# A change to a kernel

A Trainium2 kernel in raw Bass. Each change is traced through the code before it is run; then its result is given, and at the end why.

## The inputs

From the reference program:

~~~python
D_MODEL = 1024
BATCH = 1
SEQ = 256
DEPTH = 1
ATTN_HEADS = 8
ATTN_HEAD_DIM = 64
ATTN_WIDTH = ATTN_HEADS * ATTN_HEAD_DIM
KV_RANK = 256
IDX_HEADS = 8
IDX_DIM = 64
TOPK_MAX = 256
ATTN_QBLOCK = 64
N_BUCKETS = 32
MAX_DISTANCE = 128
SSM_HEADS = 16
SSM_HEAD_DIM = 64
SSM_INNER = SSM_HEADS * SSM_HEAD_DIM
SSM_GROUPS = 2
SSM_STATE = 128
CONV_WIDTH = 4
CONV_CH = SSM_INNER + 2 * SSM_GROUPS * SSM_STATE
SSD_CHUNK = 128
N_EXPERTS = 32
TOP_K = 4
D_EXPERT = D_MODEL
SWIGLU_LIMIT = 7.0
SWIGLU_ALPHA = 1.702
MOE_BLOCK = 128
EPS = 1e-6
SPLIT_SIZES = (ATTN_WIDTH, KV_RANK, IDX_HEADS * IDX_DIM, IDX_DIM, IDX_HEADS, SSM_INNER, CONV_CH, SSM_HEADS, 2 * D_MODEL)
D_IN = sum(SPLIT_SIZES)
DEPTH_2 = 2
D_MIX = D_MODEL
ATTN_WIDTH_2 = D_MIX // 2
ATTN_HEADS_2 = ATTN_WIDTH_2 // ATTN_HEAD_DIM
DILATED_PATTERNS = ((128, 1), (512, 4), (2048, 16))
ROPE_THETA = 10000.0
MLSTM_WIDTH = D_MIX - ATTN_WIDTH_2
MLSTM_HEADS = 4
MLSTM_HEAD_DIM = MLSTM_WIDTH // MLSTM_HEADS
def setup_inputs(seed=0):
    out = dict(first_inputs(seed))
    for name, value in second_inputs(seed + 1).items():
        if name != "x":
            out[name + "_2"] = value
    return out
def setup_inputs(seed=0):
    import zlib
    import numpy as np
    out = dict(_drawn_inputs(seed))
    spreads = {}
    factors = {'kv_norm': 3.515,
     'q_norm': 8.0,
     'k_norm': 7.725,
     'idx_k_ln_w': 4.987,
     'idx_k_ln_b': 6.881,
     'd_skip': 11.408,
     'b_gu': 5.946,
     'b_dn': 5.345,
     'mlstm_conv_b_2': 3.071,
     'ffn_post_g_2': 3.568,
     'conv_b': 4.06,
     'b_router': 3.035,
     'mlstm_head_g_2': 2.694}
    for name, (base, spread) in spreads.items():
        noise = np.random.default_rng([zlib.crc32(name.encode()), seed]).standard_normal(out[name].shape)
        drawn = base * np.exp(spread * noise) if base else spread * noise
        out[name] = __import__('jax').numpy.asarray(drawn.astype(out[name].dtype))
    for name, factor in factors.items():
        out[name] = (out[name] * factor).astype(out[name].dtype)
    return out
~~~

## The kernel

This version passes the check below. Parts that the changes do not touch are left out, as marked.

~~~python
from contextlib import ExitStack
import math
import numpy as np
import concourse.bass as bass
from concourse import mybir
F32 = mybir.dt.float32
I32 = mybir.dt.int32
ACT = mybir.ActivationFunctionType
ALU = mybir.AluOpType
AX = mybir.AxisListType
P = 128
D = 1024
L = 256
KC = D // P
NT = L // P
# ... lines 16 to 19 left out
SH, SG, SN = 16, 2, 128
# ... lines 21 to 23 left out
E, TOP_K, DE = 32, 4, 1024
# ... lines 25 to 31 left out
FF = ((8 * D // 3 + 255) // 256) * 256
FC = FF // P
SLOT = 4096
SLOTS = 4
MOE_SLOTS = 8
TWINS = 2
BANKS = 8
FAR = -3.0e38
NEG = -1.0e30
C_Q, C_KV, C_QI, C_KI = 0, 512, 768, 1280
C_Z, C_XBC, C_DT, C_GATE = 1352, 2376, 3912, 3928
D_IN = C_GATE + 2 * D
class Layout:
    def __init__(self, parts):
        self.at, self.n = {}, 0
        for name, n in parts:
            self.at[name] = (self.n, n)
            self.n += n
# ... lines 50 to 56 stand in the diff
                 ("kv_norm", 2), ("q_norm", 1), ("k_norm", 1), ("ln_w", 1), ("ln_b", 1), ("ssm_norm", KC),
                 ("dt_bias", SH), ("a_log", SH), ("d_skip", SH), ("b_router", E), ("rel_bias", HEADS), ("eps", 1)])
PARAMS2 = Layout([("mix_pre", KC), ("ffn_pre", KC), ("conv_w", 8 * 5), ("conv_b", 8), ("head_g", MH),
                  ("ffn_w", 2 * FC * 3), ("ffn_b", 2 * FC), ("gate_b", 1)])
def constants():
    out = np.zeros((P, CONSTS.n), np.float32)
    def put(name, v):
        a, n = CONSTS.at[name]
        v = np.asarray(v, np.float32)
        out[:v.shape[0], a:a + n] = v.reshape(v.shape[0], n)
    i, j = np.arange(P)[:, None], np.arange(P)[None, :]
    put("ident", i == j)
# ... lines 69 to 74 stand in the diff
    put("causal", np.where(k <= q, 0.0, FAR))
    put("mlstm_mask", np.concatenate([np.where(j >= i, 0.0, NEG), np.zeros((P, P)), np.where(j <= i, 0.0, NEG)], axis=1))
    put("flip", i + j == P - 1)
# ... lines 78 to 91 left out
    pair = np.zeros((P, P))
# ... lines 93 to 97 left out
class Uses:
    def __init__(self, full, free, names, inc=1, base=None, twice=(), first=0):
        n = len(full)
        self.full, self.free, self.inc = full, free, inc
        self.base = list(base or [0] * n)
        self.at = {}
        self.per, self.fills_per, self.filled = [0] * n, [0] * n, {}
        for i, name in enumerate(names):
            assert name not in self.at, name
# ... lines 107 to 113 stand in the diff
    def _value(self, name, it):
        b, u = self.at[name]
        return it * self.per[b] + (self.base[b] + u)
    def empty(self, *name, it=0):
        return self.free[self.at[name][0]], self._value(name, it)
    def ready(self, *name, it=0):
        b = self.at[name][0]
        return self.full[b], it * (self.fills_per[b] * self.inc) + (self.base[b] + self.filled[name]) * self.inc
    def released(self, *name, it=0):
        return self.free[self.at[name][0]], self._value(name, it) + 1
    def fills(self, *name):
        return self.full[self.at[name][0]], self.inc
    def frees(self, *name):
        return self.free[self.at[name][0]], 1
    def after(self, passes=1):
        return [b + passes * p for b, p in zip(self.base, self.fills_per)]
class Steps:
    def __init__(self, eng, sem):
        self.eng, self.sem, self.n = eng, sem, 0
# ... lines 133 to 136 left out
    def restart(self):
# ... lines 138 to 146 stand in the diff
    u += [("dots", 1, g) for g in range(4)] + [("a", 5)] + [("kT", t) for t in range(NT)]
# ... lines 148 to 158 left out
    u += [("ya", 2), ("a", 11)] + [("yT", 1, j) for j in range(2)] + [("ya", 3), ("m", 11)]
    u += [("ys", p) for p in range(4)]
    u += [("x1", 0, 0), ("x1", 0, 1), ("x1", 1, 0), ("nT", 0, 0), ("nT", 0, 1), ("x1", 1, 1), ("nT", 1, 0), ("x1", 1, 2)]
    u += [("rl", 0), ("rl", 1), ("nT", 1, 1), ("nT", 1, 2)]
# ... lines 163 to 170 stand in the diff
    return s
WIN_LAST = [("q", 1), ("qi", 0), ("kw", 1), ("xbc", 1), ("xbc", 3), ("xbc", 5), ("z", 0, 1), ("z", 1, 1)]
# ... lines 173 to 175 left out
QUARTERS = 4
def pair_slots(u):
    return [("gu", u, q, e) for q in range(QUARTERS) for e in range(2)] + [("wd", u, half, e) for half in range(2) for e in range(2)]
PAIR_BANKS = [name for u in range(TWINS) for name in pair_banks(u)]
PAIR_SLOTS = [name for u in range(TWINS) for name in pair_slots(u)]
def layer_banks(l):
    tiles = range(NT)
    u = [("rT", l, j) for j in range(2)] if l == 0 else []
    u += [("aq", l, 0)] + ([("nT", l, 0, 0, j) for j in range(2)] if l == 0 else [])
    u += [("ak", l, 0)] + [("nT", l, 0, 1, j) for j in range(2)]
    u += [("gT", l), ("mqk", l, 0), ("gg", l), ("mqk", l, 1), ("bc", l), ("mqk", l, 2), ("nrT", l), ("mqk", l, 3), ("mt", l)]
    u += [("aq", l, 1), ("mb", l)] + [("rr", l, j) for j in range(4)] + [("ak", l, 1)]
    u += [("qT", l, 0), ("kT", l, 0)] + [("qk", l, i) for i in range(MH)] + [("mv", l, 0), ("qT", l, 1), ("kT", l, 1)]
    u += [("S", l, 0, g) for g in range(4)] + [("mv", l, 1)] + [("S", l, 1, g) for g in range(4)]
    u += [("av", l, 0)] + [("num", l, 0, j) for j in range(4)] + [("av", l, 1)] + [("num", l, 1, j) for j in range(4)]
    u += [("PT", l, 0, j) for j in range(4)] + [("mo", l, 0), ("O", l, 0), ("hT", l, 0)]
    u += [("PT", l, 1, j) for j in range(4)] + [("mo", l, 1), ("hT", l, 1), ("O", l, 1)]
    u += [("mix", l, t, j) for t in tiles for j in range(2)]
    u += [("nT", l, 1, 0, j) for j in range(2)] + [("up", l, 0), ("up", l, 1)] + [("nT", l, 1, 1, j) for j in range(2)]
    u += [("up", l, c) for c in range(2, FC)]
    u += [("down", l, t, j) for t in tiles for j in range(2)]
    if l + 1 < LAYERS:
        u += [("nT", l + 1, 0, 0, j) for j in range(2)]
    return u
# ... lines 200 to 209 left out
def lay_out(i):
# ... lines 211 to 215 left out
    b_ada = np.concatenate([col(i["b_ada"][0, 0:3 * D]), col_pairs(i["b_ada"][0, 3 * D:5 * D]), col(i["b_ada"][0, 5 * D:])], axis=1)
# ... lines 217 to 238 left out
class Arena:
    def __init__(self, ap, at=0):
        self.ap, self.at = ap, at
    def take(self, *dims):
        n = int(np.prod(dims))
        assert self.at + n <= self.ap.shape[1], (self.at, n, self.ap.shape)
        v = self.ap[:, self.at:self.at + n]
        self.at += n
        if len(dims) == 2:
            v = v.rearrange("p (a b) -> p a b", a=dims[0])
        if len(dims) == 3:
            v = v.rearrange("p (a b c) -> p a b c", a=dims[0], b=dims[1])
        return v
def matmul(pe, out, lhsT, rhs, first=True, last=True, **kw):
    return pe.matmul(out, lhsT, rhs, start=first, stop=last, **kw)
# ... lines 254 to 257 left out
class Memory:
    def __init__(self, nc, ctx):
# ... lines 260 to 265 left out
        self.consts, self.params = sb("consts_sb", CONSTS.n), sb("params_sb", PARAMS.n)
        self.mod, self.small, self.route = sb("mod_sb", 48), sb("small", 1024), sb("route", 512)
        self.flag = ctx.enter_context(nc.sbuf_tensor("flag", [P, 1], I32))
        self.work = sb("work", WORK)
# ... lines 270 to 275 left out
        self.psum = ctx.enter_context(nc.psum_tensor("psum", [P, BANKS, 512], F32))
    def K(self, name, rows=P):
        return CONSTS.of(self.consts, name, rows)
    def prm(self, name, rows=P):
        return PARAMS.of(self.params, name, rows)
# ... lines 281 to 283 left out
    def slot(self, i, *dims):
        n = int(np.prod(dims))
        ring, at = (self.ring, i * SLOT) if i < SLOTS else (self.work, WORK - (MOE_SLOTS - i) * SLOT)
        v = ring[:, at:at + n]
        return v.rearrange("p (a b) -> p a b", a=dims[0])
WORK = 26800
PAIRS_OF_HEADS = (0, 1, 4, 5)
class Experts:
    def __init__(self, mem, sem, tag):
# ... lines 293 to 298 left out
        self.down_bias_in = sem("bdn_in" + tag)
# ... lines 300 to 305 stand in the diff
        self.moved = sem("moved" + tag)
        self.step = sem("experts_step" + tag)
        self.mem = mem
        R = Arena(mem.route)
# ... lines 310 to 312 left out
        A = Arena(mem.work)
# ... lines 314 to 322 left out
        assert A.at <= WORK - (MOE_SLOTS - SLOTS) * SLOT
    def load(self, sp, io, S, slot, name, p):
        kind, u, part, e = name
# ... lines 326 to 331 stand in the diff
        sp.dma_start(dst, src.rearrange("a (p k) n -> p (a k) n", p=P)).then_inc(*S.fills(*name))
        sp.nop().then_inc(self.rest_in[part], 16)
    def load_by_halves(self, sp, io, S, slot, names, p, between=None):
        for m in range(2):
            for name in names:
                part, e = name[2:]
                src = io["w_dn"][bass.ds(2 * p + e, 1), part * 512:part * 512 + 512, :].rearrange("a (p m k) n -> m p (a k) n", p=P, m=2)
                sp.dma_start(slot(S.no(name), 4, 1024)[:, 2 * m:2 * m + 2], src[m])\
# ... lines 340 to 345 stand in the diff
            if kind == "gu" and part < QUARTERS - 1:
                return self.quarter_used, (it - turn) * 3 * TWINS + (3 * u + part + 1)
            if kind == "wd" and part == 0:
# ... lines 349 to 352 left out
        for i, name in enumerate(PAIR_SLOTS):
            if i < skip:
                continue
            if i < MOE_SLOTS + 2 and skip:
# ... lines 357 to 359 left out
                continue
            if name[3] == 0:
                earlier = i - MOE_SLOTS
                sp.wait_ge(*last_use(PAIR_SLOTS[earlier], it, int(earlier < 0)))
# ... lines 364 to 369 stand in the diff
        def earlier(name):
# ... lines 371 to 373 left out
        for c in range(4):
            n0 = DE * (c % 2) + 512 * (c // 2)
            pool.dma_start(self.b_gu[32 * c:32 * c + 2, :], io["b_gu"][bass.ds(2 * p, 2), n0:n0 + 512]).then_inc(self.bias_in, 16)
# ... lines 377 to 384 left out
    def pick(self, dve, e2, B=None, it=0, u=0):
# ... lines 386 to 402 left out
    def gather(self, pe, B, psum, pair, it=0, tag=(), banks=(0, 1)):
# ... lines 404 to 426 left out
    def take_gathered(self, act, B, psum, it=0, tag=(), banks=(0, 1)):
# ... lines 428 to 438 left out
    def products(self, pe, mem, B, S, it, u):
        psum, K = mem.psum, mem.K
        columns = (("g", u, 0), ("u", u, 0), ("g", u, 1), ("u", u, 1))
# ... lines 442 to 460 left out
        for q in range(QUARTERS):
            pe.wait_ge(self.rows_ready, it * 4 * TWINS + (4 * u + q + 1))
            ws = []
            for e in range(2):
                pe.wait_ge(*S.ready("gu", u, q, e, it=it))
                ws.append(mem.slot(S.no(("gu", u, q, e)), 2, 2048))
            if q < QUARTERS - 1:
                for k in range(2):
                    for c in range(4):
                        if q == 0 and k == 0:
                            pe.wait_ge(*B.empty(*columns[c], it=it))
# ... lines 472 to 474 left out
                ins.then_inc(self.quarter_used, 1)
# ... lines 476 to 485 stand in the diff
            for i in range(4):
                ins = pe.transpose(psum[:, B.no(("aT", u, half)), i * P:(i + 1) * P],
                                   self.act[:, half].rearrange("p (n k) -> p k n", k=4)[:, i], K("ident"))
# ... lines 489 to 498 left out
        for half in range(2):
# ... lines 500 to 518 left out
        for half in range(2):
# ... lines 520 to 538 left out
        for half in range(2):
# ... lines 540 to 552 left out
    def add_up(self, dve, B, psum, x, it, u):
        for j in range(2):
            dve.wait_ge(*B.ready("dn", u, j, it=it))
            dve.tensor_tensor(self.out[:, j], psum[:, B.no(("dn", u, j))], self.mem.gain[:, j * 512:(j + 1) * 512], ALU.mult)\
               .then_inc(*B.frees("dn", u, j))
        for t in range(NT):
            for j in range(2):
                dve.wait_ge(*B.ready("y", u, t, j, it=it))
                v = x[:, t, j * 512:(j + 1) * 512]
                dve.tensor_tensor(v, v, psum[:, B.no(("y", u, t, j))], ALU.add).then_inc(*B.frees("y", u, t, j))
        dve.wait_ge(*B.released("y", u, NT - 1, 1, it=it))
def first_block(nc, ctx, io, mem):
    sem = lambda n: ctx.enter_context(nc.semaphore(n))
    x, h, psum, mod, gain = mem.x, mem.h, mem.psum, mem.mod, mem.gain
    K, prm, slot = mem.K, mem.prm, mem.slot
    line_one = nc.dram_tensor("bias_line", [1, HEADS * 384], F32, kind="Internal").ap()
    line = nc.dram_tensor("bias_lines", [P, HEADS * 384], F32, kind="Internal").ap()
    bank_full = [sem(f"bank_full{b}") for b in range(BANKS)]
# ... lines 571 to 578 stand in the diff
    params_in = sem("params_in_1")
    small_in = sem("small_in")
    tables_in = sem("tables_in")
    act_step, dve_step = sem("act_step"), sem("dve_step")
    cond_ready = sem("cond_ready")
    ada_done, ada_in, ada_tail = sem("ada_done"), sem("ada_rows_in"), sem("ada_tail_in")
# ... lines 585 to 590 stand in the diff
    line_ready, line_out, bias_in = sem("line_ready"), sem("line_out"), sem("bias_in")
    relu_used = sem("relu_used")
# ... lines 593 to 605 left out
    A = Arena(mem.work)
# ... lines 607 to 611 left out
    acc = A.take(3, 512)
# ... lines 613 to 619 left out
    lg_at = A.at
    lg = A.take(HEADS, L)
    keep, score = A.take(NT, L), A.take(NT, L)
    pt_at = A.at
# ... lines 624 to 630 stand in the diff
    top = Arena(mem.work, pt_at + 1024).take(4, L)
    dta_spread = Arena(mem.work, pt_at + 2048).take(NT, P)
    A3 = Arena(mem.work, at)
# ... lines 634 to 644 left out
    SM = Arena(mem.small)
    cond, st, rs = SM.take(KC, 32), SM.take(64), SM.take(64)
    a1, a2 = SM.take(KC), SM.take(KC)
# ... lines 648 to 652 left out
    w_r, brow = SM.take(KC, E), SM.take(1, E)[:, 0]
# ... lines 654 to 656 left out
    ident, ones = K("ident"), K("ones")[:, 0:P]
    def feature_pairs(v):
        return v.rearrange("p (q n k) -> p q k n", q=2, k=2)
    def kpm(ap):
        return ap.rearrange("(k p) n -> p k n", p=P)
    def sync(sp):
        sp.dma_start(mem.params[:, :], io["params"]).then_inc(params_in, 16)
        early = CONSTS.at["ssd_mask"][0]
        sp.dma_start(mem.consts[:, 0:early], io["consts"][:, 0:early]).then_inc(small_in, 16)
        sp.dma_start(x, io["x"].rearrange("(t p) d -> p t d", p=P)).then_inc(x_in, 16)
        order = front_slots()
# ... lines 668 to 675 stand in the diff
        def load(src, *name):
            if order.index(name) >= SLOTS:
                sp.wait_ge(*slot_used(order[order.index(name) - SLOTS]))
            k, n = src.shape[0] // P, src.shape[1]
            sp.dma_start(slot(S.no(name), k, n), kpm(src)).then_inc(*S.fills(*name))
        win = [(C_Q, 512), (C_KV, 512), (C_QI + 256, 328)] + [(C_XBC + 512 * j, 512) for j in range(3)] + \
# ... lines 682 to 693 stand in the diff
                sp.wait_ge(*slot_used(order[order.index(name) - SLOTS]))
                dst = slot(S.no(name), KC, 328 + SH)
                sp.dma_start(dst[:, :, 0:328], kpm(io["w_in"][:, win[2][0]:win[2][0] + 328])).then_inc(*S.fills(*name))
# ... lines 697 to 706 stand in the diff
                load(io["w_in"][:, C_GATE + 512 * j:C_GATE + 512 * j + 512], *name)
            elif kind == "wo":
                load(io["w_attn_o"], *name)
            elif kind == "wso":
# ... lines 711 to 713 left out
        for name in PAIR_SLOTS[0:2]:
            sp.wait_ge(*slot_used(order[order.index(("wout", 0)) - 4 + SP.no(name)]))
# ... lines 716 to 721 left out
        for name in PAIR_SLOTS[6:MOE_SLOTS]:
            sp.wait_ge(*slot_used(("wout", SP.no(name))))
# ... lines 724 to 728 left out
        with sp.If(X.more_rounds(sp)):
# ... lines 730 to 732 left out
            sp.wait_ge(*BP.ready("dn", TWINS - 1, 1, it=ROUNDS * (PAIRS // TWINS) - 1))
        sp.wait_ge(*BP.ready("u", TWINS - 1, 1, it=PAIRS // TWINS - 1))
    def gpsimd(pool):
        pool.memset(cond, 0.0).then_inc(X.zeroed, 1)
        pool.memset(xbc[:, :, 0:3], 0.0).then_inc(X.zeroed, 1)
        pool.memset(dta_spread, 0.0).then_inc(X.zeroed, 1)
# ... lines 739 to 745 stand in the diff
        pool.wait_ge(line_out, 16)
# ... lines 747 to 752 left out
        for l in range(LAYERS):
            n = KC * 16
            pool.dma_start(mem.staged[:, l * PARAMS2.n:(l + 1) * PARAMS2.n], io["params2"][l]).then_inc(mem.staged_in, 16)
            pool.dma_start(mem.staged_gates[:, l * n:(l + 1) * n].rearrange("p (k n) -> p k n", k=KC),
                           kpm(io["w_in_2"][l, :, 3584:3600])).then_inc(mem.staged_in, 16)
# ... lines 758 to 762 left out
        with pool.If(X.more_rounds(pool)):
            with pool.Fori(1, ROUNDS) as r:
                with pool.Fori(0, PAIRS // TWINS) as i:
                    for u in range(TWINS):
                        X.load_biases(pool, io, BP, i * TWINS + u, r * (PAIRS // TWINS) + i, u)
    def tensor(pe, behind):
        pe.wait_ge(params_in, 16)
        pe.wait_ge(small_in, 16)
# ... lines 771 to 788 stand in the diff
            for k in range(KC):
# ... lines 790 to 819 stand in the diff
            return ins
        def by_feature(name, w, c0, rhs=h, kc=KC):
            pe.wait_ge(*B.empty(*name))
            for i in range(2):
                for k in range(kc):
                    ins = matmul(pe, bank(*name)[:, i * L:(i + 1) * L], w[:, k, c0 + i * P:c0 + (i + 1) * P], rhs[:, k],
                                 k == 0, k == kc - 1)
            ins.then_inc(*B.fills(*name))
        def wait_slot(*name):
            pe.wait_ge(*S.ready(*name))
            return slot(S.no(name), KC, 512)
        def transposes(name, blocks):
            pe.wait_ge(*B.empty(*name))
            for i, b in enumerate(blocks):
                ins = pe.transpose(bank(*name)[0:b.shape[1], i * P:(i + 1) * P], b, ident)
            ins.then_inc(*B.fills(*name))
        def first_transposes(i):
# ... lines 837 to 855 stand in the diff
        by_token(("kw",), w, 256, 72 + SH)
        pe.wait_ge(*B.empty("bvec"))
        pe.wait_ge(tables_in, 16)
        matmul(pe, bank("bvec")[0:HEADS, 0:384], prm("rel_bias", BUCKETS), K("bucket", BUCKETS)).then_inc(*B.fills("bvec"))
        def conv_inputs(j):
            w = wait_slot("win", 3 + j)
# ... lines 862 to 1048 left out
        def router(t, ks):
            if 0 in ks:
                pe.wait_ge(*B.empty("rl", t))
            for k in ks:
                if k % 2 == 0:
                    part = [j for j in range(3) if X1_COLS.get((t, j), (0, 0))[0] <= P * k < X1_COLS.get((t, j), (0, 0))[1]][0]
# ... lines 1055 to 1103 left out
    def scalar(act):
        step = Steps(act, act_step)
# ... lines 1106 to 1109 left out
        def take(out, in_, *name, func=ACT.Copy, **kw):
            act.wait_ge(*B.ready(*name))
            act.activation(out, in_, func, **kw).then_inc(*B.frees(*name))
        def bank(*name):
            return psum[:, B.no(name)]
# ... lines 1115 to 1123 left out
        def mean_root(t):
            act.activation(rms[:, t, 0:1], ms[:, t, 1:2], ACT.Sqrt, scale=1.0 / D, bias=ms[:, t, 0:1]).then_inc(var_ready, 1)
        def ada_rows(out, j):
            take(out, bank("a", j), "a", j)
            act.wait_ge(*B.released("a", j))
            act.nop().then_inc(ada_in, 1)
        step(act.activation(rms[:, 0, 0:1], prm("eps"), ACT.Sqrt))
        for t in range(NT):
            act.wait_ge(x_in, 16)
            for j in range(2):
                mean_squares(t, j, z[:, 0, 0:512])
# ... lines 1135 to 1143 stand in the diff
                act.activation(h[:, k], bank("xh", i)[:, c * L:(c + 1) * L], ACT.Identity, scale=a1[:, k:k + 1], bias=mod[:, k:k + 1])\
                    .then_inc(h1_ready[0], 1)
            act.wait_ge(h1_ready[0], i + 2)
            act.nop().then_inc(*B.frees("xh", i))
# ... lines 1148 to 1154 stand in the diff
            take(kw[:, t], bank("kw", t)[:, 0:72 + SH], "kw", t)
# ... lines 1156 to 1176 left out
        for j, dst in enumerate((k_tok, v_tok)):
# ... lines 1178 to 1186 left out
        step(act.activation(dt, dt, ACT.Exp, scale=-1.0))
# ... lines 1188 to 1300 left out
    def vector(dve):
        step = Steps(dve, dve_step)
        TS, TT, STT = dve.tensor_scalar, dve.tensor_tensor, dve.scalar_tensor_tensor
        def bank(*name):
            return psum[:, B.no(name)]
        def two(v, n=2):
            return v.rearrange("p (a b) -> p a b", a=n)
        def take(ins, *name):
            ins.then_inc(*B.frees(*name))
            dve.wait_ge(*B.released(*name))
# ... lines 1311 to 1329 left out
        for t in range(NT):
            dve.wait_ge(var_ready, t + 1)
# ... lines 1332 to 1346 stand in the diff
                TS(h[:, k], bank("xh", i)[:, c * L:(c + 1) * L], a1[:, k:k + 1], mod[:, k:k + 1], ALU.mult, ALU.add)\
                    .then_inc(h1_ready[1], 1)
            dve.wait_ge(h1_ready[1], i + 1)
            dve.nop().then_inc(*B.frees("xh", i))
        for t in range(NT):
            dve.wait_ge(*B.released("q", t))
# ... lines 1353 to 1359 stand in the diff
            dve.wait_ge(*B.released("kw", t))
            step(dve.tensor_reduce(cnt[:, t:t + 1], kw[:, t, 0:64], AX.X, ALU.add))
# ... lines 1362 to 1370 left out
        dve.wait_ge(*B.ready("bvec"))
        dve.tensor_copy(line_sb, bank("bvec")[0:HEADS, 0:384]).then_inc(*B.frees("bvec"))
        dve.wait_ge(*B.released("bvec"))
        dve.nop().then_inc(line_ready, 1)
        for t in range(NT):
            step(TT(dtv[:, t], kw[:, t, 72:72 + SH], prm("dt_bias"), ALU.add))
        signal(STT(out=dt, in0=dtv, scalar=-1.0, in1=dtv, op0=ALU.mult, op1=ALU.max), dt_abs, 1)
# ... lines 1378 to 1409 left out
            step(dve.tensor_tensor_scan(rank, K("ones")[:, 0:n], eq, 0.0, ALU.mult, ALU.add))
# ... lines 1411 to 1413 left out
        for t in range(NT):
# ... lines 1415 to 1430 left out
            causal = two(K("causal"))[:, t, 0:nk]
# ... lines 1432 to 1553 left out
        def norm(t):
# ... lines 1555 to 1614 left out
        dve.nop().then_inc(mem.x_ready, 1)
    return {"sync": sync, "gpsimd": gpsimd, "tensor": tensor, "scalar": scalar, "vector": vector}
def second_block(nc, ctx, io, mem, out):
    sem = lambda n: ctx.enter_context(nc.semaphore(n))
    x, h, psum = mem.x, mem.h, mem.psum
    K, slot = mem.K, mem.slot
    bank_full = [sem(f"bank_full_2_{b}") for b in range(BANKS)]
    bank_free = [sem(f"bank_free_2_{b}") for b in range(BANKS)]
# ... lines 1623 to 1629 stand in the diff
    post_in = [sem("mix_post_in"), sem("ffn_post_in")]
    down_used = sem("down_used")
# ... lines 1632 to 1641 left out
        sem(n) for n in ("tap_ready", "conv2_ready", "gelu_ready", "hid_ready"))
    out_done = sem("out_done")
    ident, ones, flip = K("ident"), K("ones")[:, 0:P], K("flip")
    eps = mem.prm("eps")
    def prm(l, name, rows=P):
        return PARAMS2.of(mem.staged[:, l * PARAMS2.n:(l + 1) * PARAMS2.n], name, rows)
# ... lines 1648 to 1650 left out
    A = Arena(mem.work)
# ... lines 1652 to 1658 left out
    lg_at = A.at
# ... lines 1660 to 1680 left out
    SM = Arena(mem.small)
# ... lines 1682 to 1689 left out
    def half(v, j):
        return v[:, j * 512:(j + 1) * 512]
# ... lines 1692 to 1695 left out
    def bank(*name):
        return psum[:, B.no(name)]
    kinds = ("mix", "down")
    def sync(sp):
        last = {}
# ... lines 1701 to 1709 left out
        for i, name in enumerate(slots):
            kind, l, j = name
# ... lines 1712 to 1715 left out
            if kind == "up":
                dst = slot(S.no(name), KC, 512)
                for part in range(2):
                    src = io["w_up_2"][l, :, part * FF + 256 * j:part * FF + 256 * j + 256]
                    sp.dma_start(dst[:, :, part * 256:part * 256 + 256], src.rearrange("(k p) n -> p k n", p=P)).then_inc(*S.fills(*name))
                continue
            if kind == "down":
                n = min(4, FC - 4 * j)
                src, dst = io["w_down_2"][l, 512 * j:512 * j + n * P, :], slot(S.no(name), n, D)
            else:
                w = io["w_in_2"] if kind == "win" else io["w_out_2"]
                src, dst = w[l, :, 512 * j:512 * j + 512], slot(S.no(name), KC, 512)
# ... lines 1728 to 1733 left out
    def gpsimd(pool):
        step = Steps(pool, pool_step)
# ... lines 1736 to 1739 left out
        def gain_rows(l, s):
            src = bass.AP(tensor=io["post"].tensor, offset=(2 * l + s) * D, ap=[[0, P], [1, D]])
# ... lines 1742 to 1762 left out
    def tensor(pe):
        def empty(*name):
            pe.wait_ge(*B.empty(*name))
        def evicted(*name):
            pe.wait_ge(*B.released(*name))
        def ready(*name):
            pe.wait_ge(*S.ready(*name))
            return slot(S.no(name), KC, 512)
# ... lines 1771 to 1790 left out
        def by_token(kind, l, t, j):
            w = ready("win", l, j)
            token_part((kind, l, t), t, w, range(KC))
        def by_feature(name, w, c0):
            empty(*name)
            for i in range(2):
                for k in range(KC):
                    ins = matmul(pe, bank(*name)[:, i * L:(i + 1) * L], w[:, k, c0 + i * P:c0 + (i + 1) * P], h[:, k],
                                 k == 0, k == KC - 1)
            ins.then_inc(*B.fills(*name))
# ... lines 1801 to 2042 left out
        step = Steps(act, act_step)
        def take(out_, in_, *name, func=ACT.Copy, **kw_):
            act.wait_ge(*B.ready(*name))
            act.activation(out_, in_, func, **kw_).then_inc(*B.frees(*name))
# ... lines 2047 to 2050 left out
        def squares(src, sq, n, j, done=None):
# ... lines 2052 to 2194 left out
    def vector(dve):
        step = Steps(dve, dve_step)
        TS, TT, STT = dve.tensor_scalar, dve.tensor_tensor, dve.scalar_tensor_tensor
        def filled(*name):
            dve.wait_ge(*B.ready(*name))
        def take(ins, *name):
            ins.then_inc(*B.frees(*name))
            dve.wait_ge(*B.released(*name))
# ... lines 2203 to 2256 left out
            step(dve.tensor_tensor_scan(nm_row[0:MH, 0], K("ones", MH), bank("nrT", l)[0:MH, 0:L], 0.0, ALU.mult, ALU.min))
            take(dve.tensor_tensor_scan(nm_row[0:MH, 1], K("ones", MH), bank("nrT", l)[0:MH, L:], 0.0, ALU.mult, ALU.min), "nrT", l)
# ... lines 2259 to 2392 left out
def program(nc, shapes):
    io = {name: nc.dram_tensor(name, shapes[name], F32, kind="ExternalInput").ap() for name in INPUTS}
    out = nc.dram_tensor("out", [L, D], F32, kind="ExternalOutput").ap()
    with ExitStack() as ctx:
        mem = Memory(nc, ctx)
        first = first_block(nc, ctx, io, mem)
# ... lines 2399 to 2427 left out
~~~

## The check

Each version is built for the chip and then run in the instruction-level simulator with its race detector on. The run must end, and the outputs must be finite and agree with the reference within bounds. A version can fail by a data race, a semaphore race, a deadlock, NaN or inf, wrong values, a read of memory that it has not written, or a refusal by the build. The simulator fills memory that was never written with NaN and refuses most reads of bytes that still belong to an earlier tile.

## Change 1, to the kernel above

~~~diff
--- before.py
+++ after.py
@@ -50,7 +50,7 @@
     def of(self, ap, name, rows=P):
         a, n = self.at[name]
         return ap[0:rows, a:a + n]
-CONSTS = Layout([("ident", P), ("tri_le", P), ("tri_ge", P), ("ones", 2 * P), ("ssd_mask", P), ("causal", NT * L),
+CONSTS = Layout([("ident", P), ("tri_le", P), ("tri_ge", P), ("ones", 2 * P), ("halves", 2), ("ssd_mask", P), ("causal", NT * L),
                  ("mlstm_mask", 3 * P), ("flip", P), ("log_count", NT * L), ("cos", NT * 32), ("sin", NT * 32),
                  ("bucket", 384), ("slot_no", CAP), ("pair_row", P), ("stack", 16)])
 PARAMS = Layout([("c", KC), ("norm_mix", KC), ("norm_ffn", KC), ("b_ada", 48), ("conv_w", NX * 4), ("conv_b", NX),
@@ -69,6 +69,7 @@
     put("tri_le", i <= j)
     put("tri_ge", i >= j)
     put("ones", np.ones((P, 2 * P)))
+    put("halves", i % 64 == 32 * np.arange(2)[None, :])
     put("ssd_mask", np.where(i <= j, 0.0, NEG))
     q = np.arange(L).reshape(NT, P).T[:, :, None]
     k = np.arange(L)[None, None, :]
@@ -107,7 +108,7 @@
             b = (first + i) % n
             self.at[name] = (b, self.per[b])
             self.per[b] += 1
-            self.fills_per[b] += 2 if name in twice else 1
+            self.fills_per[b] += twice.get(name, 1) if isinstance(twice, dict) else 2 if name in twice else 1
             self.filled[name] = self.fills_per[b]
     def no(self, name):
         return self.at[name][0]
@@ -138,9 +139,8 @@
         self.eng.sem_clear(self.sem)
         self.n = 0
 def front_banks():
-    u = [("xh", i) for i in range(4)] + [("a", 0), ("mod",)]
-    u += [("q", t) for t in range(NT)] + [("kv", t) for t in range(NT)]
-    u += [("qi", p) for p in range(2)] + [("kw", t) for t in range(NT)] + [("bvec",)]
+    u = [("xh", i) for i in range(4)] + [("a", 0), ("mod", 0)]
+    u += [("q", t) for t in range(NT)] + [("kv",), ("a", 1), ("qi", 1), ("kw", 0), ("mod", 1), ("qi", 0), ("kw", 1), ("bvec",)]
     u += [("xbc", 0), ("xbc", 1), ("a", 4), ("kvT",), ("qT", 0), ("qT", 1), ("kiT",), ("m", 4)]
     u += [("kv_up", s, t) for s in range(2) for t in range(NT)]
     u += [("dots", 0, g) for g in range(4)] + [("xbc", 2), ("xbc", 3)]
@@ -163,8 +163,8 @@
     u += [("cum", t) for t in range(NT)] + [("count",)] + [("hg", j) for j in range(2)]
     return u
 def front_slots():
-    s = [("ada", j) for j in range(4)]
-    s += [("win", 0), ("win", 1), ("win", 2), ("win", 3), ("ada", 4), ("wkv",), ("win", 4), ("ada", 5), ("win", 5)]
+    s = [("ada", 0), ("ada", 1), ("top",), ("ada", 2), ("ada", 3), ("bottom",)]
+    s += [("win", 2), ("win", 3), ("ada", 4), ("wkv",), ("win", 4), ("ada", 5), ("win", 5)]
     s += [("win", 6), ("ada", 6), ("gate", 0), ("win", 7), ("ada", 7), ("ada", 8), ("gate", 1), ("ada", 9), ("gate", 2)]
     s += [("gate", 3), ("ada", 10), ("wo",), ("ada", 11), ("wso", 0), ("wso", 1)]
     s += [("wout", 0), ("wout", 1)]
@@ -300,6 +300,7 @@
         self.down_half = sem("down_half" + tag)
         self.first_eighth = sem("first_eighth" + tag)
         self.rest_in = [sem("rest_in" + tag + str(half)) for half in range(2)]
+        self.quarter_rest = sem("quarter_rest" + tag)
         self.quarter_used = sem("quarter_used" + tag)
         self.zeroed = sem("zeroed" + tag)
         self.weights_in = sem("weights_in" + tag)
@@ -326,6 +327,8 @@
         if kind == "gu":
             src = io["w_gu"][bass.ds(2 * p + e, 1), part * 256:part * 256 + 256, :]
             sp.dma_start(slot(S.no(name), 2, 2048), src.rearrange("a (p k) n -> p (a k) n", p=P)).then_inc(*S.fills(*name))
+            if part == QUARTERS - 1:
+                sp.nop().then_inc(self.quarter_rest, 16)
             return
         dst = slot(S.no(name), 4, 1024)
         src = io["w_dn"][bass.ds(2 * p + e, 1), part * 512:part * 512 + 512, :]
@@ -340,6 +343,12 @@
                     .then_inc(*(S.fills(*name) if m == 0 else (self.rest_in[part], 16)))
             if m == 0 and between is not None:
                 sp.wait_ge(*between)
+    def load_last_quarter(self, sp, io, S, slot, names, p):
+        for k in range(2):
+            for name in names:
+                part, e = name[2:]
+                src = io["w_gu"][bass.ds(2 * p + e, 1), part * 256:part * 256 + 256, :].rearrange("a (p k) n -> k p (a n)", p=P)
+                sp.dma_start(slot(S.no(name), 2, 2048)[:, k], src[k]).then_inc(*(S.fills(*name) if k == 0 else (self.quarter_rest, 16)))
     def load_weights(self, sp, io, S, B, slot, pair, it, skip=0, last=False):
         def last_use(name, it, turn):
             kind, u, part, e = name
@@ -364,6 +373,10 @@
             if last and name[0:3] == ("wd", TWINS - 1, 1):
                 if name[3] == 0:
                     self.load_by_halves(sp, io, S, slot, PAIR_SLOTS[i:i + 2], pair + name[1])
+                continue
+            if last and name[0:3] == ("gu", TWINS - 1, QUARTERS - 1):
+                if name[3] == 0:
+                    self.load_last_quarter(sp, io, S, slot, PAIR_SLOTS[i:i + 2], pair + name[1])
                 continue
             self.load(sp, io, S, slot, name, pair + name[1])
     def load_biases(self, pool, io, B, p, it, u):
@@ -476,10 +489,13 @@
                 if q == 0:
                     weights_and_biases()
             else:
-                for c in range(4):
-                    for k in range(2):
+                for k in range(2):
+                    if k == 1:
+                        pe.wait_ge(self.quarter_rest, it * 32 * TWINS + 32 * (u + 1))
+                    for c in range(4):
                         ins = column(c, q, k, ws)
-                    ins.then_inc(*B.fills(*columns[c]))
+                        if k == 1:
+                            ins.then_inc(*B.fills(*columns[c]))
         def flip(half):
             pe.wait_ge(self.act_ready, it * 2 * TWINS + (2 * u + half + 1))
             pe.wait_ge(*B.empty("aT", u, half, it=it))
@@ -571,8 +587,8 @@
     bank_free = [sem(f"bank_free{b}") for b in range(BANKS)]
     slot_full = [sem(f"slot_full{b}") for b in range(MOE_SLOTS)]
     B = Uses(bank_full, bank_free, front_banks())
-    S = Uses(slot_full[0:SLOTS], slot_full[0:SLOTS], front_slots(), inc=16, twice=[("win", 2)])
-    BP = Uses(bank_full, bank_free, PAIR_BANKS, base=B.after())
+    S = Uses(slot_full[0:SLOTS], slot_full[0:SLOTS], front_slots(), inc=16, twice={("win", 2): 2, ("ada", 0): 4, ("ada", 2): 4, ("ada", 1): 2, ("ada", 3): 2})
+    BP = Uses(bank_full, bank_free, PAIR_BANKS, base=B.after(), first=1)
     SP = Uses(slot_full, slot_full, PAIR_SLOTS, inc=16, base=S.after() + [0] * (MOE_SLOTS - SLOTS), first=2)
     mem.experts_done = BP.ready("dn", TWINS - 1, 1, it=PAIRS // TWINS - 1)
     mem.x_part = lambda t, j: BP.released("y", TWINS - 1, t, j, it=PAIRS // TWINS - 1)
@@ -585,6 +601,7 @@
     mod_ready = sem("mod_ready")
     var_ready = sem("var_ready")
     rstd_ready = sem("rstd_ready")
+    q_in, top_used = sem("q_columns_in"), sem("top_used")
     h1_ready = [sem("h1_left"), sem("h1_right")]
     router_in = sem("router_in")
     tok_ready = sem("tok_ready")
@@ -624,7 +641,7 @@
     pt = A.take(16, P)
     A2 = Arena(mem.work, lg_at)
     kvl, ki2, kvT, kw = A2.take(NT, 256), A2.take(NT, P), A2.take(2, L), A2.take(NT, 72 + SH)
-    acc_first = Arena(mem.work, lg_at).take(1, 512)[:, 0]
+    first_rows = (Arena(mem.work, lg_at).take(1, 512)[:, 0], acc[:, 0])
     xh = sig.rearrange("p k t -> p (k t)")[:, 0:NT * D].rearrange("p (t d) -> p t d", t=NT)
     tmp = Arena(mem.work, pt_at).take(2, 512)
     relu = Arena(mem.work, pt_at).take(2, 2, L)
@@ -668,8 +685,10 @@
         def slot_used(name):
             kind, j = name[0], name[-1]
             if kind == "ada":
-                return ada_done, j + 1
-            return B.ready(*{"win": WIN_LAST[j] if kind == "win" else None, "wkv": ("kv_up", 1, 1), "wo": ("ya", 3),
+                return (ada_done, j // 2 + 1) if j in (0, 2) else B.ready("a", j // 2 if j < 4 else j)
+            if kind == "top":
+                return top_used, 1
+            return B.ready(*{"bottom": ("qi", 0),"win": WIN_LAST[j] if kind == "win" else None, "wkv": ("kv_up", 1, 1), "wo": ("ya", 3),
                              "gate": ("ga", 1 + 2 * j) if kind == "gate" else None,
                              "wso": ("ys", 1 + 2 * j) if kind == "wso" else None,
                              "wout": ("x1", 1, 2 * j) if kind == "wout" else None}[kind])
@@ -682,12 +701,29 @@
               [(C_Z + 512 * j, 512) for j in range(2)]
         for name in front_slots():
             kind, j = name[0], name[-1]
-            if kind == "ada" and j < 3:
-                load(io["w_ada"][256 * j:256 * j + 256, 0:2 * D], *name)
-            elif name == ("ada", 3):
-                dst = slot(S.no(name), 2, 2 * D)
-                for k, arrived in enumerate((S.fills(*name), (ada_tail, 16))):
-                    sp.dma_start(dst[:, k], io["w_ada"][768 + k * P:768 + (k + 1) * P, 0:2 * D]).then_inc(*arrived)
+            if kind == "ada" and j < 4:
+                if j > 1:
+                    sp.wait_ge(*slot_used(order[order.index(name) - SLOTS])) if order.index(name) >= SLOTS else None
+                part, r0 = j // 2, 512 * (j % 2)
+                dst = slot(S.no(name), 4, 2 * 512).rearrange("p k (s n) -> p k s n", s=2)
+                src = io["w_ada"][r0:r0 + 512, 0:2 * D].rearrange("(k p) (s h n) -> h p k s n", p=P, s=2, h=2)[part]
+                if j % 2 == 0:
+                    for k in range(4):
+                        sp.dma_start(dst[:, k], src[:, k]).then_inc(*S.fills(*name))
+                else:
+                    for k in range(4):
+                        sp.dma_start(dst[:, k], src[:, k]).then_inc(*(S.fills(*name) if k < 2 else (ada_tail, 16)))
+            elif kind in ("top", "bottom"):
+                if kind == "bottom":
+                    sp.wait_ge(*slot_used(order[order.index(name) - SLOTS]))
+                r0 = 512 * (kind == "bottom")
+                dst, src = slot(S.no(name), 4, 1024), kpm(io["w_in"][r0:r0 + 512, 0:1024])
+                sp.dma_start(dst[:, :, 0:512], src[:, :, 0:512]).then_inc(q_in, 16)
+                sp.dma_start(dst[:, :, 512:], src[:, :, 512:]).then_inc(*S.fills(*name))
+                if kind == "bottom":
+                    sp.dma_start(mem.consts[:, early:], io["consts"][:, early:]).then_inc(tables_in, 16)
+                    sp.dma_start(w_r.rearrange("p (q k) n -> p q (k n)", k=2),
+                                 io["w_router"].rearrange("(q p k) n -> p q (k n)", p=P, k=2)).then_inc(router_in, 16)
             elif kind == "ada":
                 load(io["w_ada"][:, 512 * j:512 * j + 512], *name)
             elif name == ("win", 2):
@@ -697,10 +733,6 @@
                 sp.dma_start(dst[:, :, 328:], kpm(io["w_in"][:, C_DT:C_DT + SH])).then_inc(*S.fills(*name))
             elif kind == "win":
                 load(io["w_in"][:, win[j][0]:win[j][0] + win[j][1]], *name)
-                if j == 1:
-                    sp.dma_start(mem.consts[:, early:], io["consts"][:, early:]).then_inc(tables_in, 16)
-                    sp.dma_start(w_r.rearrange("p (q k) n -> p q (k n)", k=2),
-                                 io["w_router"].rearrange("(q p k) n -> p q (k n)", p=P, k=2)).then_inc(router_in, 16)
             elif kind == "wkv":
                 load(io["w_kv_up"], *name)
             elif kind == "gate":
@@ -739,7 +771,7 @@
         def bias_rows(part):
             src = bass.AP(tensor=io["b_ada"].tensor, offset=part * D, ap=[[0, P], [1, D]])
             pool.dma_start(gain, src).then_inc(gain_in, 16)
-        pool.wait_ge(*S.ready("win", 0))
+        pool.wait_ge(*S.ready("bottom"))
         bias_rows(2)
         pool.wait_ge(line_ready, 1)
         pool.dma_start(line_one.rearrange("a (h n) -> (a h) n", h=HEADS), line_sb).then_inc(line_out, 16)
@@ -771,18 +803,19 @@
         def bank(*name):
             return psum[:, B.no(name)]
         def ada_first(j):
+            part, r = divmod(j, 2)
             pe.wait_ge(*S.ready("ada", j))
-            w = slot(S.no(("ada", j)), 2, 2 * D)
-            if j == 0:
-                pe.wait_ge(*B.empty("a", 0))
-            for k in range(2):
-                if (j, k) == (3, 1):
-                    first_transposes(3)
-                    pe.wait_ge(ada_tail, 16)
-                for g in range(4):
-                    ins = matmul(pe, bank("a", 0)[32 * g:32 * g + 32], cond[:, 2 * j + k], w[:, k, 512 * g:512 * g + 512],
-                                 (j, k) == (0, 0), (j, k) == (3, 1))
-            ins.then_inc(ada_done, 1)
+            w = slot(S.no(("ada", j)), 8, 512)
+            if r == 0:
+                pe.wait_ge(*B.empty("a", part))
+            for k in range(4):
+                if (r, k) == (1, 2):
+                    pe.wait_ge(ada_tail, 32 * (part + 1))
+                for s in range(2):
+                    g = 2 * (k % 2) + s
+                    ins = matmul(pe, bank("a", part)[32 * g:32 * g + 32], cond[:, 4 * r + k], w[:, 2 * k + s],
+                                 r == 0 and k < 2, r == 1 and k >= 2)
+            ins.then_inc(*(B.fills("a", part) if r else (ada_done, 1)))
         def ada(j):
             w = wait_slot("ada", j)
             pe.wait_ge(*B.empty("a", j))
@@ -790,30 +823,26 @@
                 g = k % 4
                 ins = matmul(pe, bank("a", j)[32 * g:32 * g + 32], cond[:, k], w[:, k], k < 4, k >= 4)
             ins.then_inc(*B.fills("a", j))
-            pe.wait_ge(*B.ready("a", j))
-            pe.nop().then_inc(ada_done, 1)
-        def sum_first():
-            pe.wait_ge(ada_in, 1)
-            pe.wait_ge(*B.empty("mod"))
+        def sum_first(part):
+            pe.wait_ge(ada_in, part + 1)
+            pe.wait_ge(*B.empty("mod", part))
             for i in range(4):
-                ins = matmul(pe, bank("mod")[:, 4 * i:4 * i + 4], acc_first[:, i * P:(i + 1) * P], ident[:, 0:P:32])
-            ins.then_inc(*B.fills("mod"))
+                ins = matmul(pe, bank("mod", part)[:, 2 * i:2 * i + 2], first_rows[part][:, i * P:(i + 1) * P], K("halves"))
+            ins.then_inc(*B.fills("mod", part))
         def sum_mod(j):
-            pe.wait_ge(ada_in, j - 2)
+            pe.wait_ge(ada_in, j - 1)
             pe.wait_ge(*B.empty("m", j))
             for i in range(4):
                 ins = matmul(pe, bank("m", j)[:, i:i + 1], feature_pairs(acc[:, j % 3])[:, i // 2, i % 2], ones[:, 0:1])
             ins.then_inc(*B.fills("m", j))
         def mod_rows(j):
-            pe.wait_ge(ada_in, j - 2)
+            pe.wait_ge(ada_in, j - 1)
             pe.wait_ge(*B.empty("m", j))
             matmul(pe, bank("m", j), ones, acc[:, j % 3]).then_inc(*B.fills("m", j))
         def by_token(name, w, c0, n, lhs=h, kc=KC):
             for t in range(NT):
                 pe.wait_ge(*B.empty(*name, t))
                 for k in range(kc):
-                    if name == ("q",) and t == 0:
-                        pe.wait_ge(h1_ready[k // 2 % 2], 2 * (k // 4) + k % 2 + 1)
                     ins = matmul(pe, bank(*name, t)[:, 0:n], lhs[:, k, t * P:(t + 1) * P], w[:, k, c0:c0 + n],
                                  k == 0, k == kc - 1)
                 ins.then_inc(*B.fills(*name, t))
@@ -837,19 +866,56 @@
             pe.wait_ge((x1n_left, x1n_right)[i // 2], NT)
             transposes(("xh", i), [xh[:, t, k * P:(k + 1) * P] for k in (2 * i, 2 * i + 1) for t in range(NT)])
         pe.wait_ge(cond_ready, 1)
-        for j in range(2):
-            ada_first(j)
-            first_transposes(j)
+        def q_part(part):
+            w = slot(S.no(("bottom" if part else "top",)), 4, 1024)
+            pe.wait_ge(q_in, 16 * (part + 1))
+            for t in range(NT):
+                if part == 0:
+                    pe.wait_ge(*B.empty("q", t))
+                for k in range(4):
+                    if t == 0:
+                        pe.wait_ge(h1_ready[k // 2], 2 * part + k % 2 + 1)
+                    ins = matmul(pe, bank("q", t), h[:, 4 * part + k, t * P:(t + 1) * P], w[:, k, 0:512], (part, k) == (0, 0), (part, k) == (1, 3))
+                if part == 1:
+                    ins.then_inc(*B.fills("q", t))
+        def kv_part(part):
+            pe.wait_ge(*S.ready("bottom" if part else "top"))
+            w = slot(S.no(("bottom" if part else "top",)), 4, 1024)
+            if part == 0:
+                pe.wait_ge(*B.empty("kv"))
+            for t in range(NT):
+                for k in range(4):
+                    ins = pe.matmul(bank("kv")[:, t * 256:(t + 1) * 256], h[:, 4 * part + k, t * P:(t + 1) * P], w[:, k, 512:768],
+                                    start=(part, t, k) == (0, 0, 0), stop=(part, k) == (1, 3), skip_group_check=True)
+            if part == 1:
+                ins.then_inc(*B.fills("kv"))
+        def qi_part(part, i):
+            w = slot(S.no(("bottom" if part else "top",)), 4, 1024)
+            if (part, i) == (0, 0):
+                pe.wait_ge(*B.empty("qi", 0))
+            for k in range(4):
+                ins = pe.matmul(bank("qi", 0)[:, i * L:(i + 1) * L], w[:, k, 768 + i * P:768 + (i + 1) * P], h[:, 4 * part + k],
+                                start=(part, i, k) == (0, 0, 0), stop=(part, k) == (1, 3), skip_group_check=True)
+            if i == 1:
+                ins.then_inc(*(B.fills("qi", 0) if part else (top_used, 1)))
+        first_transposes(0)
+        first_transposes(1)
+        ada_first(0)
+        first_transposes(2)
+        first_transposes(3)
+        ada_first(1)
+        sum_first(0)
+        q_part(0)
         ada_first(2)
-        first_transposes(2)
+        kv_part(0)
         ada_first(3)
-        pe.wait_ge(ada_done, 4)
-        pe.nop().then_inc(*B.fills("a", 0))
-        sum_first()
-        by_token(("q",), wait_slot("win", 0), 0, 512)
-        w = wait_slot("win", 1)
-        by_token(("kv",), w, 0, 256)
-        by_feature(("qi", 0), w, 256)
+        qi_part(0, 0)
+        sum_first(1)
+        qi_part(0, 1)
+        q_part(1)
+        kv_part(1)
+        for i in range(2):
+            qi_part(1, i)
         pe.wait_ge(*S.ready("win", 2))
         w = slot(S.no(("win", 2)), KC, 328 + SH)
         by_feature(("qi", 1), w, 0)
@@ -1135,9 +1201,9 @@
             mean_root(t)
             act.wait_ge(rstd_ready, t + 1)
             act.activation(xh[:, t, 0:512], x[:, t, 0:512], ACT.Copy, scale=rms[:, t, 1:2]).then_inc(x1n_left, 1)
-        ada_rows(acc_first, 0)
-        act.wait_ge(mod_ready, 1)
-        for i in (0, 2):
+        for part, i in ((0, 0), (1, 2)):
+            ada_rows(first_rows[part], part)
+            act.wait_ge(mod_ready, part + 1)
             act.wait_ge(*B.ready("xh", i))
             for c in range(2):
                 k = 2 * i + c
@@ -1148,7 +1214,9 @@
         for t in range(NT):
             take(q_tok[:, t], bank("q", t), "q", t)
         for t in range(NT):
-            take(kvl[:, t], bank("kv", t)[:, 0:256], "kv", t)
+            act.wait_ge(*B.ready("kv"))
+            ins = act.activation(kvl[:, t], bank("kv")[:, t * 256:(t + 1) * 256], ACT.Copy)
+        ins.then_inc(*B.frees("kv"))
         take(qiT[:, 0:2], two(bank("qi", 0)), "qi", 0)
         take(qiT[:, 2:4], two(bank("qi", 1)), "qi", 1)
         for t in range(NT):
@@ -1332,15 +1400,15 @@
             signal(dve.reciprocal(rms[:, t, 1:2], rms[:, t, 0:1]), rstd_ready, t + 1)
             TS(xh[:, t, 512:], x[:, t, 512:], rms[:, t, 1:2], None, ALU.mult).then_inc(x1n_right, 1)
         dve.wait_ge(params_in, 16)
-        dve.wait_ge(*B.ready("mod"))
-        by_chunk = lambda v: v.rearrange("p (a b) -> p a b", a=4)
-        take(TT(by_chunk(mod[:, 0:16]), bank("mod")[:, 0:16].rearrange("p (b a) -> p a b", a=4), by_chunk(prm("b_ada")[:, 0:16]),
-                ALU.add), "mod")
         def scale_columns(a, norm, base):
-            step(STT(out=a, in0=mod[:, base:base + KC], scalar=1.0, in1=norm, op0=ALU.add, op1=ALU.mult))
-        scale_columns(a1, prm("norm_mix"), 8)
-        dve.nop().then_inc(mod_ready, 1)
-        for i in (1, 3):
+            step(STT(out=a, in0=mod[:, base:base + a.shape[1]], scalar=1.0, in1=norm, op0=ALU.add, op1=ALU.mult))
+        for part, i in ((0, 1), (1, 3)):
+            half = lambda v: v[:, 0:2 * KC].rearrange("p (s h n) -> p s h n", s=2, h=2)[:, :, part]
+            cols = slice(4 * part, 4 * part + 4)
+            dve.wait_ge(*B.ready("mod", part))
+            take(TT(half(mod), bank("mod", part)[:, 0:8].rearrange("p (n s) -> p s n", s=2), half(prm("b_ada")), ALU.add), "mod", part)
+            scale_columns(a1[:, cols], prm("norm_mix")[:, cols], 8 + 4 * part)
+            dve.nop().then_inc(mod_ready, 1)
             dve.wait_ge(*B.ready("xh", i))
             for c in range(2):
                 k = 2 * i + c
@@ -1353,7 +1421,7 @@
             step(TT(tmp[:, 0], q_tok[:, t], q_tok[:, t], ALU.mult))
             step(dve.tensor_reduce(st[:, 8 * t:8 * t + 8], two(tmp[:, 0], 8), AX.X, ALU.add))
         for t in range(NT):
-            dve.wait_ge(*B.released("kv", t))
+            dve.wait_ge(*B.released("kv"))
             step(TT(tmp[:, 0, 0:256], kvl[:, t], kvl[:, t], ALU.mult))
             step(dve.tensor_reduce(st[:, 16 + t:17 + t], tmp[:, 0, 0:256], AX.X, ALU.add))
         for t in range(NT):
@@ -1623,7 +1691,7 @@
     slot_full = [sem(f"slot_full_2_{b}") for b in range(SLOTS)]
     LL = range(LAYERS)
     slots = [name for l in LL for name in layer_slots(l)]
-    B = Uses(bank_full, bank_free, [name for l in LL for name in layer_banks(l)], first=BANKS - 1)
+    B = Uses(bank_full, bank_free, [name for l in LL for name in layer_banks(l)])
     S = Uses(slot_full, slot_full, slots, inc=16, twice=[("up", l, j) for l in LL for j in range(FC // 2)], first=2)
     act_step, dve_step, pool_step = sem("act_step_2"), sem("dve_step_2"), sem("pool_step_2")
     pads_ready = sem("pads_ready")
~~~

### Trace

1. Hunks in diff order.
- CONSTS gains "halves" (2 columns) before ssd_mask; `constants()` fills it.
- `Uses` accepts a dict of fill counts.
- front_banks: "kv" becomes one bank; ("a",1) is added and "mod" becomes two banks.
- front_slots: "top" and "bottom" replace win 0 and win 1.
- Experts: new semaphore quarter_rest, new load_last_quarter, and the q=3 loop runs k outermost.
- S and BP arguments change; q_in and top_used are new; first_rows replaces acc_first.
- SP: slot_used and the load loop change; the tables and router DMAs move behind "bottom".
- Pool waits for "bottom".
- PE: ada_first, sum_first, q_part, kv_part and qi_part; ada_in offsets change.
- ACT and DVE: two-part modulation and a shared kv eviction.
- Second block: first=0.

2. Constants. `i % 64 == 32 * np.arange(2)` gives column 0 ones at rows 0 and 64, and column 1 ones at rows 32 and 96. `early` is the start of ssd_mask, so "halves" arrives under small_in, which PE waits for. Growth is 8 bytes per partition.

3. Banks. The front list to bvec had 15 names and now has 16. By bank: 0 xh0, kv, xbc0; 1 xh1, a1, xbc1; 2 xh2, qi1, a4; 3 xh3, kw0, kvT; 4 a0, mod1, qT0; 5 mod0, qi0, qT1; 6 q0, kw1, kiT; 7 q1, bvec, m4. Every later name moves by one bank, and BP first=1 and second-block first 7→0 move with it.

4. Does PE deadlock? Its order is xh0, xh1, ada_first(0), xh2, xh3, ada_first(1), mod0, q_part(0), ada_first(2), and so on. ada_first(2) needs xh1 freed, which DVE does in part 0. kv_part(0) needs xh0, freed by ACT in part 0. qi_part(0,0) needs mod0, freed by DVE's take. sum_first(1) needs a0, freed by ACT's take, and ada_in 2, which follows ada_first(3). q_part(1) needs h1_ready 3 and 4, raised by i=2 on ACT and i=3 on DVE. No cycle appears.

5. Modulation arithmetic. For j=1 (part 0, r=1), k=2, s=1: g=1, cond chunk 6, w index 5. The DMA placed rows 512+256.., columns 1024+0.. there. Each quadrant g gets one start (r=0, k<2) and sums four products. sum_first yields column 2i+s; DVE reads it as (n s) into mod column 8s+4·part+n, matching `half(prm("b_ada"))`. scale_columns uses base 8+4·part with four columns. The values are right.

6. Shared-bank groups. kv starts only at (0,0,0); t=1 lands on cleared bits and overwrites, then accumulates. The Trainium skill's PSUM page gives this as a valid idiom for disjoint columns. qi 0 works the same way: i=1 finds its bits clear. sum_first(1) in between writes bank 4, not bank 5.

7. ACT's kv eviction: only the t=1 activation raises the free semaphore, while DVE reads kvl[:,0]. The ScalarE queue is strict FIFO, and the increment sits on an engine instruction issued after the t=0 one. The printed pages state FIFO order, so this carries only a little residual risk.

8. acc[:,0] as first_rows[1]: its next writer is ada 6 on ACT, which waits for ("a",6). PE fills that after its sum_first(1) read, in order. Closed.

9. Slots: ada0 0, ada1 1, top 2, ada2 3, ada3 0, bottom 1, win2 2, win3 3, ada4 0, wkv 1. bottom waits for B.ready("a",0), win2 for top_used, win3 for ada_done 2, ada4 for B.ready("a",1), wkv for ("qi",0). Each follows the last PE read of its slot. The slot semaphores are safe: ada3 adds to slot_full 0 only after PE passed ready at 64.

10. Does ada_tail have that protection? SP issues ada1 with `(S.fills(*name) if k < 2 else (ada_tail, 16))`, so ada1's k=2 and k=3 DMAs raise it. ada3's k=2 and k=3 DMAs raise it too. PE in ada_first(1) waits `pe.wait_ge(ada_tail, 32 * (part + 1))`, that is 32. ada3 (order index 4) is issued after slot_used(("ada",0)) = (ada_done, 1). That increment comes from the last matmul of ada_first(0), which needs only ada0's slot_full.

11. Is there another path that orders ada1's tail before ada3's issue? SP waits for nothing else between them: ada1, top and ada2 carry no wait, since their indices are below SLOTS. PE reaches the 32 wait only in ada_first(1), after ada_done 1. So ada3's 16+16 can be in flight together with ada1's 16+16, and the value 32 can be formed from ada1's k=2 and ada3's k=2. The Trainium skill's DMA page says completion is not FIFO per issuing engine, and that two in-flight DMAs sharing one semaphore can satisfy a wait early. This wait can therefore be met by the wrong increments, and PE could then read w for k=3 before it lands.

12. q_in has the same shape. top's q half raises it by 16 and bottom's by 16; PE waits for 16 in q_part(0). bottom is issued after B.ready("a",0), which ada_first(1) completes. Nothing in that chain waits for top's DMA; PE's q_in wait comes later, after sum_first(0). So bottom's increments can meet the 16.

13. quarter_rest, by contrast: ordinary loads raise it by SP nops, 32 per u, and those ahead of the `X.more_rounds` branch are all earlier in SP order than the last DMAs. Without the loads under `X.more_rounds`, the final wait equals the whole total, so it cannot be met early. Whether the front loads of slots 6 and 7 go through `load` is left out. In the q=3 loop fills are raised at k=1 for each column, one per bank; the four columns use separate banks and start/stop follow the unseen `column`.

14. Weighing. Arithmetic, banks, slots and deadlock close. What stays open is the pair of DMA semaphores shared by two transfers with an intermediate wait: ada_tail at 32, met first, then q_in at 16. In a simulator that completes one queue in order, the values would be right, so wrong data is unlikely to be seen first. A check of semaphore increments against waits should object at ada_tail. A data-race report on the slot bytes is the secondary form of the same fault. The forecast is a semaphore race, with some chance that the detector accepts same-queue DMA order.

Verdict before the run: it fails with a semaphore race (chance of passing: 30 in 100).

### Result

The version failed with a semaphore race.

~~~text
SemaphoreRace: SP (I-72) increments semaphore 134:ada_tail_in from 32 to 48 and is not ordered after PE (I-1170)'s wait for it >= 32, which can be met by SP (I-61) (incremented it to 16), SP (I-62) (incremented it to 32) and also by SP (I-62) (incremented it to 32) and this update: on hardware the wait may pass after either.
~~~

## Trying a fix

Steps 10 and 11 found this: PE's I-1170 is `ada_first(1)`'s wait for 32, I-61 and I-62 are ada1's tail DMAs, and I-72 is ada3's first. The message pairs I-62, not I-61, with I-72. Ada3's tail needs ada1's landed first; step 12's `q_in` likewise.

~~~diff
--- before.py
+++ after.py
@@ -713,4 +713,6 @@
                 else:
                     for k in range(4):
+                        if (part, k) == (1, 2):
+                            sp.wait_ge(ada_tail, 32)
                         sp.dma_start(dst[:, k], src[:, k]).then_inc(*(S.fills(*name) if k < 2 else (ada_tail, 16)))
             elif kind in ("top", "bottom"):
@@ -719,4 +721,6 @@
                 r0 = 512 * (kind == "bottom")
                 dst, src = slot(S.no(name), 4, 1024), kpm(io["w_in"][r0:r0 + 512, 0:1024])
+                if kind == "bottom":
+                    sp.wait_ge(q_in, 16)
                 sp.dma_start(dst[:, :, 0:512], src[:, :, 0:512]).then_inc(q_in, 16)
                 sp.dma_start(dst[:, :, 512:], src[:, :, 512:]).then_inc(*S.fills(*name))
~~~

Each later increment is now ordered after the increments that PE's earlier wait counts, so it cannot stand in for one. Both new SP waits depend only on DMAs that SP has already issued, so they add no deadlock, and no semaphore is added. A fault hidden by the first report remains possible, chiefly in the left-out loads that must raise `quarter_rest`, or in the shared kv eviction. A pass is more likely than not. Chance of passing: 75 in 100.

The patched version passed the check.

The run confirms that the two SP waits together satisfy the check; it did not test the `q_in` wait alone, and the patched version was not run on a chip. The patch cures the fault, and SP, with its later loads queued behind each wait, now waits for ada1's tail and for top's first half to land. "Ada3's tail needs ada1's landed first" is too strong: by the same rule one semaphore per part would also close it.

## Why change 1 failed

For a wait for at least a count, a later increment is safe when it is ordered after the wait, or after the increments that the wait counted. The patch supplies the second order. On a chip the fault is real: the Trainium skill's page on DMA bandwidth and descriptors says that two DMAs in flight sharing a semaphore can pass a wait early, so PE could read weights that have not landed. Before the change `ada_tail` was raised once in the printed lines, by ("ada", 3) alone.

The trace in hindsight. Steps 10 and 11 decided it, and their order argument holds. Step 10's "needs only ada0's slot_full" is too narrow: `ada_first(0)` also comes after `cond_ready`, a free bank and two transposes on PE, but in the printed lines none of these waits for ada1's tail. Step 11 names one of the possible pairs and the message names another; the mechanism is the same. Step 12's order argument holds for `q_in` too, though no run reported it. The pass settles step 7's kv eviction and step 13's `quarter_rest` waits for the checker only. Step 8's next writer of `acc[:, 0]` and step 13's front loads and its "whole total" rested partly on left-out lines, the latter because the loads under `X.more_rounds` are not printed. Step 14's in-order simulator was a guess.

To carry over. When a change makes several DMAs share a semaphore with a wait below its final total, check that each later increment is ordered after that wait, or after the increments that the wait counts; an order after some earlier step of the waiting engine is not enough on its own.
